# A change to a kernel

A Trainium2 kernel in raw Bass. Each change is traced through the code before it is run; then its result is given, and at the end why.

## The inputs

From the reference program:

~~~python
D_MODEL = 1024
BATCH = 1
SEQ = 256
DEPTH = 2
N_MIXERS = 2
N_SSD = (DEPTH + 1) // 2
N_FOX = DEPTH // 2
EPS = 1e-6
SSD_EXPAND = 2
SSD_D_INNER = SSD_EXPAND * D_MODEL
SSD_HEAD_DIM = 64
SSD_HEADS = SSD_D_INNER // SSD_HEAD_DIM
SSD_GROUPS = 4
SSD_HPG = SSD_HEADS // SSD_GROUPS
SSD_STATE = 128
SSD_CONV = 4
SSD_CHUNK = 128
SSD_CONV_DIM = SSD_D_INNER + 2 * SSD_GROUPS * SSD_STATE
SSD_IN_DIM = SSD_D_INNER + SSD_CONV_DIM + SSD_HEADS
FOX_HEAD_DIM = 64
FOX_HEADS = D_MODEL // FOX_HEAD_DIM
FOX_D = FOX_HEADS * FOX_HEAD_DIM
FOX_IN_DIM = 4 * FOX_D + FOX_HEADS
Q_BLOCK = 128
D_FF = 2816
FFN_CONV = 3
DEPTH_2 = 1
N_META = 16
BLOCK = 128
MLA_HEADS = 8
QK_NOPE = 64
QK_ROPE = 32
V_HEAD = 64
Q_LORA = 256
KV_LORA = 128
ROPE_THETA = 10000.0
MLA_WIDTH = MLA_HEADS * V_HEAD
CONV_CH = 512
CONV_K = 31
CONV_WIDTH = CONV_CH
MIX_WIDTH = MLA_WIDTH + CONV_WIDTH
IN_COLS = 2 * CONV_CH + Q_LORA + KV_LORA + QK_ROPE
N_KEYS = 128
N_EXPERTS = N_KEYS * N_KEYS
PEER_HEADS = 8
def setup_inputs(seed=0):
    out = dict(first_inputs(seed))
    for name, value in second_inputs(seed + 1).items():
        if name != "x":
            out[name + "_2"] = value
    return out
def setup_inputs(seed=0):
    import zlib
    import numpy as np
    out = dict(_drawn_inputs(seed))
    spreads = {}
    factors = {'mix_norm_g': 3.358,
     'ffn_norm_g': 4.5,
     'ssd_conv_b': 3.243,
     'ssd_norm_g': 4.706,
     'fox_q_norm_g': 8.0,
     'fox_k_norm_g': 8.0,
     'ffn_conv_b': 6.569,
     'g_mix_norm_2': 3.02,
     'g_q_2': 5.916,
     'g_kv_2': 3.88,
     'conv_b_2': 3.1,
     'g_conv_ln_2': 13.636,
     'b_conv_ln_2': 13.439,
     'g_out_attn_2': 16.05,
     'g_out_conv_2': 16.586,
     'g_ffn_norm_2': 32.053,
     'g_final_2': 7.969}
    for name, (base, spread) in spreads.items():
        noise = np.random.default_rng([zlib.crc32(name.encode()), seed]).standard_normal(out[name].shape)
        drawn = base * np.exp(spread * noise) if base else spread * noise
        out[name] = __import__('jax').numpy.asarray(drawn.astype(out[name].dtype))
    for name, factor in factors.items():
        out[name] = (out[name] * factor).astype(out[name].dtype)
    return out
~~~

## The kernel

This version passes the check below. Parts that the changes do not touch are left out, as marked.

~~~python
import math
import numpy as np
import concourse.bass as bass
from concourse import mybir
F32 = mybir.dt.float32
F32R = mybir.dt.float32r
BF16 = mybir.dt.bfloat16
U32 = mybir.dt.uint32
I32 = mybir.dt.int32
ACT = mybir.ActivationFunctionType
ALU = mybir.AluOpType
AX = mybir.AxisListType
P = 128
D = 1024
KC = D // P
SEQ = 256
META = 16
T2 = META + SEQ
NT = SEQ // P
EPS = 1e-6
# ... lines 21 to 24 left out
HEADS = 32
# ... lines 26 to 29 left out
FH = 16
# ... lines 31 to 42 left out
U_SOUT = U_Z + 8
U_FFN0 = U_SOUT + 8
FFN_UNITS = FT + FT // 2
U_FQ = U_FFN0 + FFN_UNITS
U_FOUT = U_FQ + 16
U_FFN1 = U_FOUT + 4
U_CQ = U_FFN1 + FFN_UNITS
U_CKV = U_CQ + 1
U_CONV = U_CKV + 1
U_MOUT = U_CONV + 4
U_WQ = U_MOUT + 4
U_PEER = U_WQ + 4
PAIRS = NKEY // 2
RING = 3
GT = 4
GROUPS_OF_TOKENS = SEQ // GT
HALF = UNIT // 2
EXP_AT = 20
LISTS_AT = 26
GATES_AT = LISTS_AT + 2
GATES_END = GATES_AT + GROUPS_OF_TOKENS // 2
# ... lines 64 to 69 stand in the diff
for _name, _k in (("mix0", 8), ("ffn0", 8), ("mix1", 8), ("ffn1", 8), ("mix2", 8), ("ffn2", 8),
                  ("sconv", XBC_TILES * 5), ("snorm", 16), ("fconv0", FT * 4), ("fconv1", FT * 4),
                  ("cconv", CT * 32), ("gout", 8), ("gq", 2), ("gkv", 1), ("final", 8), ("fqk", 2)):
    COLS[_name] = _n
    _n += _k
NCOLS = _n
ROWS = {}
_n = 0
for _name, _k in (("dtb", HEADS), ("alog", HEADS), ("dskip", HEADS), ("bf", FH),
                  ("lng", 512), ("lnb", 512)):
    ROWS[_name] = _n
    _n += _k
NROWS = _n
class Chain:
    def __init__(self, eng, sem):
        self.eng, self.sem, self.n = eng, sem, 0
    def lag(self, ins):
        self.n += 1
        ins.then_inc(self.sem, 1)
        if self.n > 1:
            self.eng.wait_ge(self.sem, self.n - 1)
# ... lines 91 to 96 left out
def build(nc, A, out):
    base = (nc.sbuf_base + 63) // 64 * 64
    place = {"at": base}
    def sb(name, shape, dt=F32, at=None):
        size = int(np.prod(shape[1:])) * (2 if dt == BF16 else 4)
        size = (size + 31) // 32 * 32
        off = place["at"] if at is None else at
        t = nc.alloc_sbuf_tensor_at(name, shape, dt, offset=off)
# ... lines 105 to 127 left out
    xc = sb("xc", [P, KC, SEQ], F32R, at=xh_at)
    xcl = sb("xcl", [P, KC, SEQ], F32R, at=xh_at + KC * SEQ * 4)
# ... lines 130 to 138 left out
    xn = sb("xn", [P, NT, D])
    oh = sb("oh", [P, 2, 2, SEQ], F32R)
    ol = sb("ol", [P, 2, 2, SEQ], F32R)
    tmp = [sb(f"tmp{i}", [P, 512]) for i in range(4)]
    ones = sb("ones", [P, P])
    tri = sb("tri", [P, P])
    identb = sb("identb", [P, P], BF16)
    negm = sb("negm", [P, T2], BF16)
    cols = sb("cols", [P, NCOLS])
    rrow = sb("rrow", [P, T2])
    rc = sb("rc", [P, 8])
# ... lines 150 to 167 left out
    sz = tmp[2], tmp[3]
    def first_half(g, t):
        return sz[t][:, 0:256] if g % 2 == 0 else tmp[0][:, t * 256:(t + 1) * 256]
    wdt = sb("wdt", [P, KC, HEADS], at=xn_at + 8192 - 0)
    wdth = sb("wdth", [P, KC, HEADS], F32R, at=xn_at + 8192 + 1024)
    wdtl = sb("wdtl", [P, KC, HEADS], F32R, at=xn_at + 8192 + 2048)
    dtv = sb("dtv", [P, 12, NT, HEADS], at=xn_at)
    sum_rows = sb("sum_rows", [P, SEQ], BF16, at=xn_at + 7168)
    head_at = sb("head_at", [P, HEADS], BF16, at=xn_at + 7680)
# ... lines 177 to 182 left out
    fq = sb("fq", [P, NT, FH, DA])
    fk = sb("fk", [P, NT, FH, DA])
    fv = sb("fv", [P, NT, D])
    fg = sb("fg", [P, NT, D])
# ... lines 187 to 189 left out
    fst = sb("fst", [P, 8, NT, FH])
    gqk = sb("gqk", [P, 1])
    wf = sb("wf", [P, KC, FH])
    wfh = sb("wfh", [P, KC, FH], F32R)
    wfl = sb("wfl", [P, KC, FH], F32R)
# ... lines 195 to 215 left out
    w2 = sb("w2", [P, KC, 2])
# ... lines 217 to 259 left out
    hf = sb("hf", [P, NT, D], at=gates_at)
    gfin = sb("gfin", [P, D], at=gates_at + 8192)
    fo = sb("fo", [P, NT, D], at=gates_at + 16384)
    ps = nc.alloc_psum_tensor("ps", [P, 8, 512], F32)
    def gate_half(b, part):
        return ps[:, 4 + 2 * b:6 + 2 * b, :].rearrange("p q (t h j) -> p j (q t) h", t=2, h=2)[:, :, :, part]
    h_save = nc.dram_tensor("h_save", (P, NT * D), F32, kind="Internal").ap()
# ... lines 267 to 283 left out
    def bc(ap, axis, shape):
        return ap.unsqueeze(axis).broadcast_to(shape)
# ... lines 286 to 298 left out
    def three(pe, o, ah, al, bh, bl, start, stop):
        pe.matmul(o, ah, bh, start=start, stop=False)
        pe.matmul(o, ah, bl, start=False, stop=False)
        return pe.matmul(o, al, bh, start=False, stop=stop)
    def pe_a(pe, s, outs, x=None, ready=None, middle=None):
        xh_, xl_ = x or (xc[:], xcl[:])
        wh, wl = cv3(hi[s][:]), cv3(lo[s][:])
        for f in range(2):
            for k in range(KC):
# ... lines 308 to 311 left out
                m = three(pe, outs[f], wh[:, k, f * P:(f + 1) * P], wl[:, k, f * P:(f + 1) * P],
                          xh_[:, k, :], xl_[:, k, :], k == 0, k == KC - 1)
        m.then_inc(unit_used, 1)
    def pe_b(pe, s, outs, width=256, x=None, ready=None, middle=None):
        wh, wl = cv3(hi[s][:]), cv3(lo[s][:])
        for i, (o, c, m_, *other) in enumerate(outs):
            xh_, xl_ = other[0] if other else x or (xc, xcl)
            if middle is not None and i == 1:
                middle()
            for k in range(KC):
                if ready is not None and i == 0 and k % 2 == 0:
                    pe.wait_ge(x_ready, ready + k // 2 + 1)
                m = three(pe, o, xh_[:, k, c:c + m_], xl_[:, k, c:c + m_], wh[:, k, 0:width], wl[:, k, 0:width],
                          k == 0, k == KC - 1)
        m.then_inc(unit_used, 1)
    def pe_w(pe, s, bh, bl, first_k, last_k, upper=None):
        wh = hi[s][:].rearrange("p (a b) -> p a b", a=2)
        wl = lo[s][:].rearrange("p (a b) -> p a b", a=2)
        for c in range(KC):
# ... lines 331 to 333 left out
            for kk in range(2):
                m = three(pe, o, wh[:, kk, c * P:(c + 1) * P], wl[:, kk, c * P:(c + 1) * P], bh[:, kk, :], bl[:, kk, :],
# ... lines 336 to 361 left out
    def act_norm(act, k, g, pending, xh_=None):
        xh_ = xc[:] if xh_ is None else xh_
# ... lines 364 to 375 left out
    def rsqrt(v, chain, dst, src, n, x=None, y=None, t=None, eps=None):
        m_, w = dst.shape[0], dst.shape[1]
# ... lines 378 to 381 left out
        elif src is not None:
            chain(v.tensor_scalar(x, src, 1.0 / n, EPS, ALU.mult, ALU.add))
# ... lines 384 to 405 left out
    def dve_norm(v, k, g, used, xh_=None, xl_=None):
        xh_ = xc[:] if xh_ is None else xh_
        xl_ = xcl[:] if xl_ is None else xl_
# ... lines 409 to 428 left out
    def dve_rows(v, k):
        v.wait_ge(ssq_mm, k + 1)
        rsqrt(v, chain_v, rrow[:, META:], ps[:, 2, 0:SEQ], D, tmp[0][:, 0:SEQ], ps[:, 2, SEQ:2 * SEQ], tmp[0][:, SEQ:2 * SEQ])
    def dve_cols(v, k):
        v.wait_ge(ssq_mm, k + 1)
        rsqrt(v, chain_v, rc[:, 0:NT], ps[:, 3, 0:NT], D, rs[:, 0, 0:NT], ps[:, 3, 16:18], rs[:, 2, 0:NT])
# ... lines 435 to 504 left out
    ct_mm, ln_ready, ln_silu = (sem(n) for n in ("ct_mm", "ln_ready", "ln_silu"))
# ... lines 506 to 515 left out
    def _(sp):
# ... lines 517 to 604 left out
    def _(pool):
# ... lines 606 to 611 left out
        chain(g.tensor_copy(identb[:], ident[:]))
        chain(g.memset(negm[:], 0.0))
        chain(g.affine_select(negm[:, T2 - P:], negm[:, T2 - P:], [[-1, P]], ALU.is_ge, -1e30, base=0, channel_multiplier=1))
# ... lines 615 to 632 left out
        def skip(i):
# ... lines 634 to 636 left out
            g.tensor_tensor(y_tm[:, c, cut].rearrange("p (a b) -> p a b", a=HPG), x_tm[:, c, cut].rearrange("p (a b) -> p a b", a=HPG),
                            bc(heads, 2, [P, HPG, HD]), ALU.mult).then_inc(skip_made, 1)
# ... lines 639 to 641 left out
        for i in range(8):
            skip(i)
            if i >= 1:
                u = U_Z + 2 + i
                pool.wait_ge(hi_done, u + 1)
                second(u % RING).then_inc(lo_done, 1)
        lows(U_Z + 10, U_PEER)
        with nc.gpsimd.Fori(0, PAIRS // 2) as i:
            for q in range(4):
                part = slice((q % 2) * HALF, (q % 2 + 1) * HALF)
                pool.wait_ge(e_hi_done, i * 4 + (q + 1))
                g.tensor_tensor(lo[q // 2][:, part], raw[q // 2][:, part], hi[q // 2][:, part].bitcast(F32),
                                ALU.subtract).then_inc(u_lo_done, 1)
    def chain_a(ins):
        chains["a"](ins)
    def chain_v(ins):
        chains["v"](ins)
    @block.tensor
    def _(pe):
        def dt_rows():
            pe.wait_ge(dt_split, 1)
# ... lines 663 to 670 stand in the diff
            for c in range(NT):
                pe.matmul(ps[:, 5, c * HEADS:(c + 1) * HEADS], tri[:], dtv[:, 1, c, :], start=True, stop=True)
            pe.matmul(ps[:, 5, 2 * HEADS:3 * HEADS], ones[:], dtv[:, 1, 0, :], start=True, stop=True)
            for c in range(NT):
                for part in range(3):
                    m = pe.matmul(ps[part * HEADS:(part + 1) * HEADS, 5, (c + 1) * P:(c + 2) * P], dtv[:, 1, c, :], tri[:],
                                  start=True, stop=True)
            m.then_inc(acs_mm, 1)
        def xs_turn(v):
            pe.wait_ge(xbc_silu, 4 + v + 1)
            pe.wait_ge(xs_evac, max(v, 1))
            if v >= 2:
                pe.wait_ge(xdt_made, v - 1)
            for c in range(NT):
                for f in range(2):
                    m = pe.transpose(ps[:, 2 + v % 2, (c * 2 + f) * P:(c * 2 + f + 1) * P],
                                     xsf[v % 2][:, f, c * P:(c + 1) * P], ident[:])
            m.then_inc(xs_filled, 1)
        def first_unit():
            wh, wl = cv3(hi[0][:]), cv3(lo[0][:])
            for _ in range(WARM):
                pe.matmul(ps[:, 7, 0:P], ones[:], ident[:], start=True, stop=True)
            pe.wait_ge(hi_done, 1)
            for k in range(KC):
                if k % 2 == 0:
                    pe.wait_ge(x_ready, k // 2 + 1)
                pe.matmul(ps[:, 0, 0:SEQ], wh[:, k, 0:P], xc[:, k, :], start=k == 0, stop=False)
                pe.matmul(ps[:, 0, 0:SEQ], wh[:, k, 0:P], xcl[:, k, :], start=False, stop=False)
            pe.wait_ge(lo_done, 1)
            for k in range(KC):
                pe.matmul(ps[:, 0, 0:SEQ], wl[:, k, 0:P], xc[:, k, :], start=False, stop=k == KC - 1)
            for k in range(KC):
                if k == 4:
                    pe_squares(pe, 0, True, True)
                m = three(pe, ps[:, 0, SEQ:2 * SEQ], wh[:, k, P:2 * P], wl[:, k, P:2 * P], xc[:, k, :], xcl[:, k, :],
                          k == 0, k == KC - 1)
            m.then_inc(unit_used, 1)
        def ssd():
# ... lines 709 to 735 left out
            def rowbc(i):
# ... lines 737 to 740 left out
                for q in range(2):
                    pe.matmul(ps[:, 4 + q, :], negm[:, T2 - P:], bc(identb[:], 1, [P, 4, P]), start=True, stop=False)
                    for r in range(4 * q, 4 * q + 4):
                        hd = g * HPG + r
                        m = pe.matmul(ps[:, 4 + q, (r % 4) * P:(r % 4 + 1) * P], head_at[0:3 * HEADS, hd:hd + 1].broadcast_to([3 * HEADS, P]),
                                      sum_rows[0:3 * HEADS, c * P:(c + 1) * P], start=False, stop=r % 4 == 3)
# ... lines 747 to 789 left out
        def ffn(l, u0):
# ... lines 791 to 796 left out
                    pe.wait_ge(f_read, j + (b - 1))
                first = isinstance(j, int) and j == 0
                pe_a(pe, slot, [ps[:, par, 0:SEQ], ps[:, par, SEQ:2 * SEQ]], ready=4 * k if first else None,
                     middle=(lambda: pe_squares(pe, k, True, False)) if first else None)
            def down(n, half, u, slot, first_k, last_k):
                pe.wait_ge(hi_done, u + 1)
                pe.wait_ge(lo_done, u + 1)
                pe.wait_ge(f_hid, n * 2 + (b + 2))
                pair = slice(2 * half, 2 * half + 2)
                if first_k:
                    pe.wait_ge(h_kept, 4 * k)
                pe_w(pe, slot, hdh[:, pair], hdl[:, pair], first_k, last_k)
            def turn(i, half, first_k):
                up(i * 2, i * 3 + (u0 - 1), 0, (u0 + 2) % RING)
                up(i * 2 + 1, i * 3 + u0, 1, u0 % RING)
                down(i - 1, 1 - half, i * 3 + (u0 + 1), (u0 + 1) % RING, first_k, False)
            up(0, u0, 0, u0 % RING)
            up(1, u0 + 1, 1, (u0 + 1) % RING)
            turn(1, 1, True)
            turn(2, 0, False)
            with nc.tensor.Fori(1, FT // 4) as q:
# ... lines 818 to 823 stand in the diff
                if n >= 2:
                    pe.wait_ge(t_evac, n - 1)
                b = (5, 0)[n % 2]
                for t in range(NT):
                    pe.transpose(ps[0:DA, b, t * P:(t + 1) * P], fq[:, t, n, :], ident[:])
                for t in range(NT):
                    m = pe.transpose(ps[0:DA, b, (2 + t) * P:(3 + t) * P], fk[:, t, n, :], ident[:])
                m.then_inc(t_filled, 1)
            def scores(n):
                pe.wait_ge(t_evac, n + 1)
                if n >= 2:
                    pe.wait_ge(s_exp, n - 1)
                b = 2 + n % 2
                qt = qkt[n % 2][:].rearrange("p a b -> p (a b)")
                k0, n0, n1 = SEQ, P, 2 * P
                pe.matmul(ps[:, b, 0:n0], qt[0:DA, 0:P], qt[0:DA, k0:k0 + n0], start=True, stop=False)
                pe.matmul(ps[:, b, 0:n0], identb[:], negm[:, T2 - n0:], start=False, stop=True)
                pe.matmul(ps[:, b, n0:n0 + n1], qt[0:DA, P:2 * P], qt[0:DA, k0:k0 + n1], start=True, stop=False)
                pe.matmul(ps[:, b, n0:n0 + n1], identb[:], negm[:, T2 - n1:], start=False, stop=True).then_inc(s_mm, 1)
            def turn_p(n):
                pe.wait_ge(s_exp, n + 1)
# ... lines 845 to 862 left out
                pe.wait_ge(b_evac, 7)
                turn(1)
                scores(0)
            for n in range(16):
                unit_wait(pe, U_FQ + n)
                if 2 <= n < 6:
                    pe.wait_ge(b_evac, n - 1)
                elif 6 <= n < 14:
                    pe.wait_ge(qk_norm, n - 5)
                elif n >= 14:
                    pe.wait_ge(b_evac, n - 9)
                if n == 15:
                    pe.wait_ge(qk_norm, 8)
                    turn(0)
                pe_b(pe, (U_FQ + n) % RING, [(ps[:, n % 2, t * 256:(t + 1) * 256], t * P, P) for t in range(NT)],
                     ready=8 if n == 0 else None, middle=first_heads if n == 15 else None)
                if n == 0:
                    pe_squares(pe, 2, False, True)
                if n == 1:
                    pe.wait_ge(wf_split, 1)
                    pe.wait_ge(rc_ready, 2)
# ... lines 884 to 891 stand in the diff
                    pe.matmul(ps[:, 5, 0:FH], tri[:], fst[:, 2, 0, :], start=True, stop=True)
                    pe.matmul(ps[:, 5, FH:2 * FH], ones[:], fst[:, 2, 0, :], start=True, stop=False)
                    pe.matmul(ps[:, 5, FH:2 * FH], tri[:], fst[:, 2, 1, :], start=False, stop=True).then_inc(cum_mm, 1)
            def fill(n):
                pe.wait_ge(o_gated, n + 1)
                if n >= 2:
                    pe.wait_ge(o_ready, 8 + n - 1)
                for kk in range(2):
                    for t in range(NT):
                        c = (2 * n + kk) * P
                        m = pe.transpose(ps[:, n % 2, (kk * 2 + t) * P:(kk * 2 + t + 1) * P], xn[:, t, c:c + P], ident[:])
                m.then_inc(o_filled, 1)
            def out_unit(n):
                unit_wait(pe, U_FOUT + n)
                pe.wait_ge(o_ready, 8 + n + 1)
                pe_w(pe, (U_FOUT + n) % RING, oh[:, n % 2], ol[:, n % 2], n == 0, n == 3, (o_evac, 4) if n == 0 else None)
            for n in range(H):
                if n + 1 < H:
                    scores(n + 1)
# ... lines 911 to 916 stand in the diff
                    values(n - 1)
            pe.wait_ge(t_evac, H)
            fill(0)
            fill(1)
            values(H - 1)
            out_unit(0)
            for n in range(1, 4):
                if n + 1 < 4:
                    fill(n + 1)
                out_unit(n)
        def mla():
            unit_wait(pe, U_CQ)
            def square_sums():
                pe.matmul(ps[0:META, 3, 8:9], hms[:], ones[:, 0:1], start=True, stop=True)
                for c in range(KC):
                    if c % 2 == 0:
# ... lines 933 to 939 stand in the diff
            unit_wait(pe, U_CKV)
            pe_b(pe, U_CKV % RING, [(ps[0:META, 1, 0:160], 0, META, (xmh, xml))] +
                 [(ps[:, 1, (1 + t) * 160:(2 + t) * 160], META + t * P, P) for t in range(NT)], width=160, x=(xh, xl))
            def conv_unit(n):
                unit_wait(pe, U_CONV + n)
                if n == 0:
                    pe.wait_ge(h_kept, 16)
                if n >= 2:
                    pe.wait_ge(c_read, n - 1)
                b = 4 + 2 * (n % 2)
                pe_a(pe, (U_CONV + n) % RING, [ps[:, b, 0:T2], ps[:, b + 1, 0:T2]], x=(xh[:], xl[:]))
            pe.wait_ge(row_diag, 1)
            pe.matmul(ps[:, 2, 0:META], ones[0:META, :], dgm[0:META, :], start=True, stop=True)
            for t in range(NT):
                pe.matmul(ps[:, 2, META + t * P:META + (t + 1) * P], ones[:], tmp[0][:, t * P:(t + 1) * P], start=True, stop=True)
            for t in range(NT):
                m = pe.matmul(ps[:, 3, t * P:(t + 1) * P], ones[:], tmp[0][:, (2 + t) * P:(3 + t) * P], start=True, stop=True)
            m.then_inc(row_bc, 1)
            conv_unit(0)
            conv_unit(1)
            pe.wait_ge(lat_n, 1)
            for k in range(2):
                for t in range(NT):
                    m = pe.transpose(ps[:, 2, (k * 2 + t) * P:(k * 2 + t + 1) * P], tmp[1][:, t * 256 + k * P:t * 256 + (k + 1) * P], ident[:])
            m.then_inc(lat_f, 1)
            pe.wait_ge(lat_n, 2)
            pe.transpose(ps[:, 3, 0:META], tmp[2][0:META, 0:P], ident[0:META, 0:META])
            for t in range(NT):
                m = pe.transpose(ps[:, 3, META + t * P:META + (t + 1) * P], tmp[2][:, (1 + t) * P:(2 + t) * P], ident[:])
# ... lines 969 to 1004 left out
            h0 = FH
# ... lines 1006 to 1012 left out
            def scores(n):
# ... lines 1014 to 1018 left out
                for t in range(NT):
# ... lines 1020 to 1023 left out
                    m = pe.matmul(ps[:, b, c:c + width], identb[:], negm[:, T2 - width:], start=False, stop=True)
# ... lines 1025 to 1052 left out
            taps(4)
            for n in range(MH):
                if n + 1 < MH:
                    scores(n + 1)
                if n + 2 < MH:
                    turn(n + 2)
                taps(1)
                turn_p(n)
                if n >= 1:
                    values(n - 1)
            values(MH - 1)
            taps(CONV_K)
            def fill(n):
                if n >= 2:
                    pe.wait_ge(o_ready, 12 + n - 1)
                for kk in range(2):
                    for t in range(NT):
                        c = (2 * n + kk) * P
                        m = pe.transpose(ps[:, 2 + n % 2, (kk * 2 + t) * P:(kk * 2 + t + 1) * P], mix[:, t, c:c + P], ident[:])
                m.then_inc(o_filled, 1)
            def out_unit(n):
# ... lines 1074 to 1079 stand in the diff
            pe.wait_ge(conv_done, 1)
            for t in range(NT):
                for c in range(CT):
                    m = pe.transpose(ps[:, t, c * P:(c + 1) * P], ca[:, c, t * P:(t + 1) * P], ident[:])
# ... lines 1084 to 1089 stand in the diff
            out_unit(2)
            out_unit(3)
        def routing():
            for n in range(4):
                unit_wait(pe, U_WQ + n)
                if n >= 2:
                    pe.wait_ge(wq_evac, n - 1)
                pe_a(pe, (U_WQ + n) % RING, [ps[:, n % 2, 0:SEQ], ps[:, n % 2, SEQ:2 * SEQ]], x=(xdh[:], xdl[:]),
                     ready=20 if n == 0 else None, middle=(lambda: pe_squares(pe, 5, True, True)) if n == 0 else None)
            pe.wait_ge(wq_evac, 4)
            pe.wait_ge(keys_in, 32)
            pe.wait_ge(rc_ready, 4)
            for n in range(NT * PH // 2):
                t, q = n // 4, n % 4
                if n >= 2:
                    pe.wait_ge(sc_evac, n - 1)
                for r in range(2):
                    hd = 2 * q + r
                    m = pe.matmul(ps[:, 2 + n % 2, r * 256:(r + 1) * 256], qp[:, hd, t * P:(t + 1) * P], keys[:, hd, :],
                                  start=True, stop=True)
                m.then_inc(sc_mm, 1)
# ... lines 1111 to 1116 left out
        def experts():
# ... lines 1118 to 1127 left out
            def u_half(m, s, f):
# ... lines 1129 to 1134 left out
                for k in range(KC):
                    mm = three(pe, ps[:, s, f * SEQ:(f + 1) * SEQ], wh[:, k, :], wl[:, k, :],
                               xc[:, k, :], xcl[:, k, :], k == 0, k == KC - 1)
# ... lines 1138 to 1171 left out
            def v_pair(m, s, first, last):
                pe.wait_ge(w_ready, m + 1)
                for f in range(2):
# ... lines 1175 to 1177 left out
                    for t in range(NT):
                        for n in range(2):
                            c = f * HALF + n * 512
                            mm = three(pe, ps[:, 4 + 2 * t + n, :], wgh[s][:, f, t * P:(t + 1) * P], wgl[s][:, f, t * P:(t + 1) * P],
# ... lines 1182 to 1201 left out
    def _(act):
# ... lines 1203 to 1208 left out
        s.activation(dtv[:, 8, 0, 0:1], ones[:, 0:1], ACT.Copy)
        act.wait_ge(gain_loaded, 16)
        for q in range(4):
            act.wait_ge(x_loaded[q], 16)
            act_split(act, q, 0, COLS["mix0"], lambda c: h[:, c, :], xc[:])
# ... lines 1214 to 1224 left out
        def ssd():
# ... lines 1226 to 1229 left out
            for u in range(12):
                if u == 3:
                    softplus_neg(dtv[:, 2], dtv[:, 3], dtv[:, 4], magnitudes, 1, dt_e, dt_ln)
                    act.wait_ge(rows_loaded, 16)
                    sig_a(s.activation(dtv[:, 5, 0, :], rows[:, ROWS["alog"]:ROWS["alog"] + HEADS], ACT.Exp), da_exp)
                if u == 7:
                    act.wait_ge(acs_ready, 1)
                    s.activation(dtv[:, 8, 0, :], dtv[:, 7, 0, :], ACT.Exp)
                    sig_a(s.activation(dtv[:, 9], dtv[:, 6], ACT.Exp), acs_e)
# ... lines 1239 to 1254 left out
            def z_out(n):
# ... lines 1256 to 1264 left out
                for t in range(NT):
                    dst = sz[t][:, 256:512] if n % 2 else first_half(g, t)
                    ins = s.activation(dst, src[:, t, :], ACT.Silu, scale=rc[:, t:t + 1])
# ... lines 1268 to 1274 left out
            def exps(i):
# ... lines 1276 to 1279 left out
                for r in range(HPG):
                    hd = g * HPG + r
                    ins = s.activation(dec[1 - i % 2][:, r, :], ps[:, 4 + r // 4, (r % 4) * P:(r % 4 + 1) * P], ACT.Exp,
                                       bias=dtv[:, 10, c, hd:hd + 1])
                sig_a(ins, dec_ready)
            def state_input(g):
# ... lines 1286 to 1288 left out
                for r in range(HPG):
                    hd = g * HPG + r
                    ins = s.activation(xdst[:, r, :], xdt[:, 0, hd * HD:(hd + 1) * HD], ACT.Copy, scale=dtv[:, 8, 0, hd:hd + 1])
# ... lines 1292 to 1339 left out
        def fox():
# ... lines 1341 to 1362 left out
            for n in range(16):
# ... lines 1364 to 1372 left out
                if 4 <= n < 12:
# ... lines 1374 to 1376 left out
                    for t in range(NT):
                        ins = s.activation(ps[:, 2 + q % 2, t * 256:(t + 1) * 256], src[:, t, :], ACT.Square, scale=rc[:, t:t + 1])
                    sig_a(ins, q_squares)
                else:
                    dst, fn = (fg, ACT.Sigmoid) if n < 4 else (fv, ACT.Copy)
                    for t in range(NT):
                        ins = s.activation(dst[:, t, sl], src[:, t, :], fn, scale=rc[:, t:t + 1])
                    sig_a(ins, b_evac)
                act_after(act, U_FQ + n)
                if n == 2:
                    softplus_neg(ps[:, 6, 0:2 * FH].rearrange("p (a b) -> p a b", a=2), fst[:, 4], fst[:, 5], magnitudes, 2, f_e, f_l)
            for n in range(FH):
                exps(n)
                if n + 2 < FH:
# ... lines 1391 to 1398 left out
        def mla():
            def square(q):
                act.wait_ge(x_ready, 16 + q + 1)
                s.activation(tmp[q][:], ps[:, 4 + q, :], ACT.Square).then_inc(sq_done, 1)
# ... lines 1403 to 1417 left out
            s.activation(dgm[0:META, :], ident[0:META, 0:META], ACT.Copy, scale=rc[0:META, 2:3])
            for q, r in enumerate((0, 1, 3, 4)):
                ins = s.activation(tmp[0][:, q * P:(q + 1) * P], ident[:], ACT.Copy, scale=rc[:, r:r + 1])
# ... lines 1421 to 1423 left out
            for t in range(NT):
                sig_a(s.activation(tmp[3][:, 0:256], ps[:, 0, t * 256:(t + 1) * 256], ACT.Square, scale=rc[:, t:t + 1],
# ... lines 1426 to 1429 left out
            for i in range(3):
                m_ = META if i == 0 else P
                r = rc[0:META, 2:3] if i == 0 else rc[:, i - 1:i]
                sig_a(s.activation(tmp[3][0:m_, 256:256 + P], ps[0:m_, 1, i * 160:i * 160 + P], ACT.Square, scale=r,
                             accum_out=mst[0:m_, (44, 42, 43)[i]:(45, 43, 44)[i]]), lat_ssq)
                act.wait_ge(lat_ssq, 3 + i)
            def conv_gate(n):
# ... lines 1437 to 1439 left out
                sig_a(s.activation(tmp[3][:, 0:T2], ps[:, 5 + 2 * (n % 2), 0:T2], ACT.Sigmoid), c_sig)
# ... lines 1441 to 1450 left out
            for i in range(3):
# ... lines 1452 to 1461 left out
                sig_a(s.activation(mk[0:m_, i, :, NOPE:QD], bc(kr[0:m_, i, :], 1, [m_, MH, ROPE]), ACT.Copy), ukv_evac)
            h0 = FH
# ... lines 1464 to 1490 left out
            def squares(half, done):
                for t in range(NT):
                    src = mix[:, t, 0:512] if half == 0 else ps[:, t, :]
                    chain_a(s.activation(tmp[3][:], src, ACT.Square,
# ... lines 1495 to 1510 left out
            for t in range(NT):
                act.wait_ge(ln_ready, t + 1)
# ... lines 1513 to 1527 left out
        def routing():
# ... lines 1529 to 1532 left out
            for n in range(4):
# ... lines 1534 to 1536 left out
                if n == 1:
                    for q in range(4):
                        act.wait_ge(x_scaled, q + 1)
                        for c in (2 * q, 2 * q + 1):
                            ins = s.activation(xc[:, c, :], new_h(c), ACT.Copy)
# ... lines 1542 to 1546 left out
            for n in range(NT * PH // 2):
                t, q = n // 4, n % 4
                act.wait_ge(sc_mm, n + 1)
                sig_a(s.activation(sc[:, t, 4 * q:4 * q + 4, :].rearrange("p a b -> p (a b)"), ps[:, 2 + n % 2, :], ACT.Copy,
                                   scale=rc[:, t:t + 1]), sc_evac)
# ... lines 1552 to 1629 left out
    def _(v):
        chains["v"] = Chain(v, dve_c)
        ch = chain_v
        RH = lambda name, n: rows[:, ROWS[name]:ROWS[name] + n]
        def log1p_parts(e, l, d, q):
            ch(v.tensor_scalar(d, e, 1.0, -1.0, ALU.add, ALU.add))
            ch(v.tensor_scalar(q, d, 0.0, None, ALU.is_equal))
            ch(v.tensor_tensor(l, l, q, ALU.add))
            ch(v.tensor_tensor(d, d, q, ALU.add))
            ch(v.reciprocal(d, d))
            ch(v.tensor_tensor(l, l, d, ALU.mult))
            ch(v.tensor_tensor(l, l, e, ALU.mult))
        def ssd():
            v.wait_ge(gain_loaded, 16)
            for q in range(4):
                v.wait_ge(x_loaded[q], 16)
                dve_low(v, q, 0, COLS["mix0"], lambda c: h[:, c, :], xc[:], xcl[:])
            v.wait_ge(hi_done, 1)
            v.tensor_tensor(lo[0][:], raw[0][:], hi[0][:].bitcast(F32), ALU.subtract).then_inc(lo_done, 1)
            v.wait_ge(wdt_loaded, 16)
            ch(v.tensor_copy(wdth[:], wdt[:]))
            sig_v(v.tensor_tensor(wdtl[:], wdt[:], wdth[:].bitcast(F32), ALU.subtract), dt_split)
            dve_acc(v, 0)
            dve_rows(v, 0)
            dve_cols(v, 0)
            def dt_first():
# ... lines 1656 to 1662 stand in the diff
            def dt_finish():
                v.wait_ge(dt_ln, 1)
                log1p_parts(dtv[:, 2], dtv[:, 3], dtv[:, 4], dtv[:, 11])
                ch(v.scalar_tensor_tensor(dtv[:, 0], dtv[:, 10], 0.0, dtv[:, 3], ALU.max, ALU.add))
                v.wait_ge(da_exp, 1)
                ch(v.scalar_tensor_tensor(dtv[:, 1], dtv[:, 0], -1.0, bc(dtv[:, 5, 0, :], 1, [P, NT, HEADS]), ALU.mult, ALU.mult))
                chain_mark(v, da_ready)
            def acs():
                v.wait_ge(acs_mm, 1)
                ch(v.tensor_copy(dtv[:, 6], ps[:, 5, 0:64].rearrange("p (a b) -> p a b", a=2)))
                ch(v.tensor_tensor(dtv[:, 7, 0, :], ps[:, 5, 64:96], dtv[:, 6, 0, :], ALU.subtract))
                ch(v.tensor_scalar(dtv[:, 10], ps[:, 5, 0:64].rearrange("p (a b) -> p a b", a=2), -1.0, None, ALU.mult))
                three_h = slice(0, 3 * HEADS)
                sums = ps[three_h, 5, P:3 * P]
                second, third = slice(HEADS, 2 * HEADS), slice(2 * HEADS, 3 * HEADS)
                v.wait_ge(consts, 1)
                ch(v.tensor_tensor(head_at[three_h], identb[three_h, 0:HEADS], identb[three_h, HEADS:2 * HEADS], ALU.add))
                ch(v.tensor_tensor(head_at[three_h], head_at[three_h], identb[three_h, 2 * HEADS:3 * HEADS], ALU.add))
                ch(v.tensor_copy(sum_rows[three_h], sums))
                ch(v.tensor_tensor(sums, sums, sum_rows[three_h], ALU.subtract))
                ch(v.tensor_copy(sum_rows[second], ps[second, 5, P:3 * P]))
# ... lines 1684 to 1687 left out
            def make_xdt(n):
                v.wait_ge(xs_evac, n + 2)
                sig_v(v.tensor_tensor(xdt[:, :, n * 256:(n + 1) * 256].rearrange("p t (a b) -> p t a b", a=4),
                                      ps[:, 2 + n % 2, :].rearrange("p (t a b) -> p t a b", t=2, a=4),
                                      dtv[:, 0, :, 4 * n:4 * n + 4].unsqueeze(3).broadcast_to([P, NT, 4, HD]), ALU.mult), xdt_made)
            w0 = COLS["sconv"]
            for u in range(12):
# ... lines 1695 to 1704 left out
                ch(v.tensor_tensor(both, both, bc(rrow[:, META:], 1, [P, 2, SEQ]), ALU.mult))
# ... lines 1706 to 1722 left out
            def scale_group(g, bank):
                r, y, eps = (ps[:, bank, 256 + 8 * i:258 + 8 * i] for i in range(3))
                ch(v.memset(eps, EPS))
# ... lines 1726 to 1732 left out
            def add_y(i):
# ... lines 1734 to 1738 left out
                if c == 1:
                    v.wait_ge(yoff_mm, g + 1)
                    ch(v.tensor_tensor(tmp[1][:].rearrange("p (a b) -> p a b", a=HPG), ps[:, 7, :].rearrange("p (a b) -> p a b", a=HPG),
                                       bc(dtv[:, 9, 1, hsl(g)], 2, [P, HPG, HD]), ALU.mult))
                    ch(v.tensor_tensor(yg, yg, tmp[1][:], ALU.add))
# ... lines 1744 to 1760 left out
            for i, (g, c) in enumerate(CORE):
# ... lines 1762 to 1765 left out
                sig_v(v.tensor_tensor(dec[1 - i % 2][:], dec[1 - i % 2][:], bc(ps[:, 2, c * P:(c + 1) * P], 1, [P, HPG, P]), ALU.mult), m_ready)
# ... lines 1767 to 1772 left out
        def ffn(l, u0):
# ... lines 1774 to 1779 left out
            def tile(j, par, half, used):
# ... lines 1781 to 1787 left out
                v.tensor_tensor(both, both, bc(rrow[:, META:], 1, [P, 2, SEQ]), ALU.mult).then_inc(f_chain, 1)
# ... lines 1789 to 1807 left out
        def meta_split():
            g1, g2 = COLS["final"], COLS["mix2"]
            ch(v.tensor_tensor(gmix[:], cols[:, g1:g1 + KC], cols[:, g2:g2 + KC], ALU.mult))
            ch(v.memset(w2[:, :, 0], 1.0))
            ch(v.tensor_tensor(w2[:, :, 1], cols[:, g1:g1 + KC], cols[:, g1:g1 + KC], ALU.mult))
            v.wait_ge(meta_loaded, 16)
            ch(v.tensor_tensor(hmt[:], hm[:], hm[:], ALU.mult))
            ch(v.tensor_reduce(hms[:], hmt[:].rearrange("p a b -> p b a"), AX.X, ALU.add))
            ch(v.tensor_tensor(hmt[:], hm[:], bc(cols[:, g2:g2 + KC], 2, [P, KC, META]), ALU.mult))
            ch(v.tensor_copy(xmh[:], hmt[:]))
            ch(v.tensor_tensor(xml[:], hmt[:], xmh[:].bitcast(F32), ALU.subtract))
        def fox():
            H = FH
            st = stat[:, 32:128]
            dve_norm(v, 2, COLS["mix1"], U_FFN0 + FFN_UNITS)
            dve_acc(v, 2)
            v.wait_ge(wf_loaded, 16)
            ch(v.tensor_copy(wfh[:], wf[:]))
            sig_v(v.tensor_tensor(wfl[:], wf[:], wfh[:].bitcast(F32), ALU.subtract), wf_split)
            dve_cols(v, 2)
            gc = COLS["fqk"]
            ch(v.memset(gqk[:], 1.0))
            ch(v.scalar_tensor_tensor(gqk[0:HD], cols[0:HD, gc:gc + 1], HD ** -0.5, cols[0:HD, gc + 1:gc + 2], ALU.mult, ALU.mult))
            ch(v.memset(fq[:, :, :, HD], 1.0))
            ch(v.memset(fk[:, :, :, HD + 1], 1.0))
            pair = lambda c: ps[:, 6, c:c + 2 * FH].rearrange("p (a b) -> p a b", a=2)
# ... lines 1834 to 1840 stand in the diff
            v.wait_ge(f_l, 1)
            e, l, d = pair(0), fst[:, 4], fst[:, 6]
            q_, d2, l2 = pair(64), pair(96), pair(128)
            ch(v.tensor_scalar(d, e, 1.0, -1.0, ALU.add, ALU.add))
            ch(v.tensor_scalar(q_, d, 0.0, None, ALU.is_equal))
            ch(v.tensor_tensor(l, l, q_, ALU.add))
            ch(v.tensor_tensor(d2, d, q_, ALU.add))
            ch(v.reciprocal(d2, d2))
            ch(v.tensor_tensor(l, l, d2, ALU.mult))
            ch(v.tensor_tensor(l2, l, e, ALU.mult))
            ch(v.scalar_tensor_tensor(fst[:, 2], fst[:, 0], 0.0, l2, ALU.min, ALU.subtract))
            chain_mark(v, cum_in)
            for q in range(8):
                dst, part = (fq, fk)[q // 4], q % 4
                eight = lambda c: ps[:, 4, c:c + 8].rearrange("p (a b) -> p a b", a=2)
                x8, t8, r8 = (rs[:, i, 0:8].rearrange("p (a b) -> p a b", a=2) for i in range(3))
                v.wait_ge(q_squares, q + 1)
                sig_v(v.tensor_reduce(eight(0), ps[:, 2 + q % 2, :].rearrange("p (t a b) -> p t a b", t=2, a=4), AX.X, ALU.add), b_sq)
                ch(v.tensor_scalar(rs[:, 0, 0:8], ps[:, 4, 0:8], 1.0 / HD, EPS, ALU.mult, ALU.add))
                rsqrt(v, ch, ps[:, 4, 32:40], None, HD, rs[:, 0, 0:8], ps[:, 4, 16:24], rs[:, 1, 0:8])
                ch(v.tensor_tensor(r8, eight(32), bc(rc[:, 0:NT], 2, [P, NT, 4]), ALU.mult))
                sig_v(v.tensor_tensor(dst[:, :, 4 * part:4 * part + 4, 0:HD], ps[:, q % 2, :].rearrange("p (t a b) -> p t a b", t=2, a=4),
                                      r8.unsqueeze(3).broadcast_to([P, NT, 4, HD]), ALU.mult), qk_norm)
                if q == 3:
                    v.wait_ge(cum_mm, 1)
                    cum = ps[:, 5, 0:2 * FH].rearrange("p (a b) -> p a b", a=2)
# ... lines 1867 to 1892 left out
                    o = xn[:, t, q * 256:(q + 1) * 256]
                    ins = v.tensor_tensor(o, o, fg[:, t, q * 256:(q + 1) * 256], ALU.mult)
                sig_v(ins, o_gated)
            maxes(0)
            for n in range(H):
                if n + 1 < H:
                    maxes(n + 1)
                turned(n)
                if n % 4 == 1 and n >= 5:
                    outs(n // 4 - 1)
                if n == 3:
                    meta_split()
            out_split(v, 0, None, U_FOUT, 8, (0, 1))
            out_split(v, 1, None, U_FOUT, 8, (0, 1))
            outs(3)
            out_split(v, 2, None, U_FOUT, 8, (0, 1))
            out_split(v, 3, None, U_FOUT, 8, (0, 1))
        def mla():
            dve_norm(v, 4, gmix, U_FFN1 + FFN_UNITS, xh[:, :, META:], xl[:, :, META:])
            ch(v.memset(hc[:, :, 0:HCW - T2], 0.0))
            x5, t5 = rs[:, 0, 0:5], rs[:, 2, 0:5]
# ... lines 1914 to 1924 stand in the diff
            x6, t6 = rs[:, 0, 0:5], rs[:, 2, 0:5]
            ch(v.memset(x6, 1.0))
            v.wait_ge(row_bc, 1)
            ch(v.tensor_copy(rrow[:], ps[:, 2, 0:T2]))
            ch(v.tensor_copy(acc_f[:], ps[:, 3, 0:SEQ]))
            e5 = ps[:, 3, 320:325]
            ch(v.memset(e5, EPS))
            v.wait_ge(lat_ssq, 5)
            ch(v.scalar_tensor_tensor(x6[:, 0:2], mst[:, 40:42], 1.0 / 256, e5[:, 0:2], ALU.mult, ALU.add))
            ch(v.scalar_tensor_tensor(x6[:, 2:4], mst[:, 42:44], 1.0 / P, e5[:, 2:4], ALU.mult, ALU.add))
            ch(v.scalar_tensor_tensor(x6[0:META, 4:5], mst[0:META, 44:45], 1.0 / P, e5[0:META, 4:5], ALU.mult, ALU.add))
            rsqrt(v, ch, mst[:, 40:45], None, P, x6, ps[:, 3, 300:305], t6)
            for t in range(NT):
                ch(v.tensor_scalar(tmp[1][:, t * 256:(t + 1) * 256], ps[:, 0, t * 256:(t + 1) * 256], mst[:, 40 + t:41 + t], rc[:, t:t + 1], ALU.mult, ALU.mult))
            chain_mark(v, lat_n)
            for i in range(3):
                m_ = META if i == 0 else P
                q = (44, 42, 43)[i]
                r = rc[0:META, 2:3] if i == 0 else rc[:, i - 1:i]
                ch(v.tensor_scalar(tmp[2][0:m_, i * P:(i + 1) * P], ps[0:m_, 1, i * 160:i * 160 + P], mst[0:m_, q:q + 1], r, ALU.mult, ALU.mult))
            chain_mark(v, lat_n)
# ... lines 1946 to 1957 left out
            def conv_gate(n):
# ... lines 1959 to 1961 left out
                sig_v(v.tensor_tensor(two, two, bc(rrow[:], 1, [P, 2, T2]), ALU.mult), c_scaled)
                v.wait_ge(c_sig, n + 1)
                sig_v(v.tensor_tensor(hc[:, n, HCW - T2:], tmp[3][:, 0:T2], ps[:, b, 0:T2], ALU.mult), c_read)
# ... lines 1965 to 1974 left out
            for i in range(3):
                m_ = META if i == 0 else P
                r = rc[0:META, 2:3] if i == 0 else rc[:, i - 1:i]
# ... lines 1978 to 1983 left out
            ch(v.tensor_tensor(cqt[:], ps[:, 2, :].rearrange("p (a b) -> p a b", a=2), bc(cols[:, g0:g0 + 2], 2, [P, 2, SEQ]), ALU.mult))
# ... lines 1985 to 1992 left out
            for t in range(NT):
# ... lines 1994 to 1996 left out
                t1, t3 = (eight(tmp[2][:, q * P:(q + 1) * P]) for q in range(2))
                cosv, sinv = (bc(ps[:, 0, 384 + (2 + 2 * t + q) * 16:384 + (3 + 2 * t + q) * 16], 1, [P, MH, 16]) for q in range(2))
# ... lines 1999 to 2007 left out
            H, h0 = MH, FH
# ... lines 2009 to 2033 left out
            ch(v.memset(a2, EPS))
# ... lines 2035 to 2068 left out
            ch(v.memset(l2, EPS))
            rsqrt(v, ch, r, ag[:, :, 1], 1, rs[:, 0, 0:2], ps[:, 3, 0:2], rs[:, 2, 0:2], l2)
            for t in range(NT):
                m = ps[:, t, :]
                ch(v.scalar_tensor_tensor(m, m, ag[:, t, 0:1], RH("lng", 512), ALU.subtract, ALU.mult))
                sig_v(v.scalar_tensor_tensor(m, m, r[:, t:t + 1], RH("lnb", 512), ALU.mult, ALU.add), ln_ready)
            c2 = ps[:, 2, 8:10]
            ch(v.memset(c2, EPS))
# ... lines 2077 to 2083 left out
        def routing():
# ... lines 2085 to 2096 left out
            for q in range(4):
                v.wait_ge(x_hi, 24 + q + 1)
                v.wait_ge(x_scaled, q + 1)
                for c in (2 * q, 2 * q + 1):
                    ins = v.tensor_tensor(xcl[:, c, :], new_h(c), xc[:, c, :].bitcast(F32), ALU.subtract)
# ... lines 2102 to 2134 left out
            sig_v(v.tensor_tensor(tvf, tvf, bc(stat[:, 16:32], 2, [P, NT * PH, TOPK]), ALU.subtract), tv_sub)
# ... lines 2136 to 2142 left out
            ch(v.tensor_tensor(tvf, tvf, bc(stat[:, 16:32], 2, [P, NT * PH, TOPK]), ALU.mult))
# ... lines 2144 to 2153 left out
        def experts():
# ... lines 2155 to 2225 left out
            rsqrt(v, ch, stat[:, 4:6], stat[:, 0:2], D)
# ... lines 2227 to 2237 left out
def kernel(**inputs):
# ... lines 2239 to 2243 left out
    def by_rows(w):
        return w.reshape(-1, 2, P, D).transpose(0, 2, 1, 3).reshape(-1, P, UNIT)
    def paired(w, half):
        return w.reshape(D, 2, half // P, P).transpose(0, 2, 1, 3).reshape(D, 2 * half)
# ... lines 2248 to 2253 left out
    w2 = a["w_in_2"][0]
    lat = np.concatenate([w2[:, 1024:1440], np.zeros((D, 96), w2.dtype)], axis=1)
# ... lines 2256 to 2265 left out
    conv = lambda w, b: np.concatenate([w, b[None]], axis=0).reshape(w.shape[0] + 1, -1, P).transpose(2, 1, 0).reshape(P, -1)
# ... lines 2267 to 2278 left out
    vt = a["peer_v_2"][0].reshape(P, NKEY, D).transpose(1, 0, 2)
    arrays = {
# ... lines 2281 to 2283 left out
        "w_conv": by_columns(paired(w2[:, :1024], 512)), "w_lat": by_columns(lat),
# ... lines 2285 to 2294 left out
    A = {k: nc.dram_tensor(f"in_{k}", v.shape, F32, kind="ExternalInput").ap() for k, v in arrays.items()}
    out = nc.dram_tensor("out_0", (1, SEQ, D), F32, kind="ExternalOutput").ap()
# ... lines 2297 to 2299 left out
~~~

## The check

Each version is built for the chip and then run in the instruction-level simulator with its race detector on. The run must end, and the outputs must be finite and agree with the reference within bounds. A version can fail by a data race, a semaphore race, a deadlock, NaN or inf, wrong values, a read of memory that it has not written, or a refusal by the build. The simulator fills memory that was never written with NaN and refuses most reads of bytes that still belong to an earlier tile. The race detector takes semaphore waits and drains, with what follows from them, as order. Queue order serves between TensorE's matmuls and transposes, except in the row-tile case below; on another engine it does not order a compute instruction's write after an earlier compute instruction's read, whatever the distance. It also counts as data races, when nothing orders them, two engines on one PSUM bank and 32-partition quadrant, reads included; two matmuls from different row tiles of one tiling mode into one bank and quadrant; and two Pool instructions in which different Q7 cores both read or both write the same 16 partitions, the cores being counted from each operand's start partition. A wait on an engine's compute instruction covers its earlier compute instructions. Most reads of SBUF or PSUM bytes last written under another tensor's name are refused, padding included.

## Change 1, to the kernel above

~~~diff
--- before.py
+++ after.py
@@ -64,6 +64,7 @@
 V_HALF = NKEY
 WARM = 24
 STORES_A = 48
+SPREAD = 7
 FOX_ORDER = [12, 13, 14, 15, 0, 1, 2, 3, 4, 5, 6, 7, 8, 9, 10, 11]
 COLS = {}
 _n = 0
@@ -663,8 +664,9 @@
             for t in range(NT):
                 for k in range(KC):
                     c = t * P
-                    m = three(pe, ps[:, 4, t * HEADS:(t + 1) * HEADS], xc[:, k, c:c + P], xcl[:, k, c:c + P],
-                              wdth[:, k, :], wdtl[:, k, :], k == 0, k == KC - 1)
+                    o = ps[:, 4, t * SPREAD * HEADS:(t + 1) * SPREAD * HEADS].rearrange("p (a b) -> p a b", a=SPREAD)
+                    wide = [bc(w[:, k, :], 1, [P, SPREAD, HEADS]) for w in (wdth, wdtl)]
+                    m = three(pe, o, xc[:, k, c:c + P], xcl[:, k, c:c + P], *wide, k == 0, k == KC - 1)
             m.then_inc(dt_mm, 1)
         def cumsum():
             pe.wait_ge(da_ready, 1)
@@ -818,6 +820,9 @@
                 turn(q * 2 + 1, 1, False)
                 turn(q * 2 + 2, 0, False)
             down(FT // 2 - 1, 0, u0 + FFN_UNITS - 1, (u0 + FFN_UNITS - 1) % RING, False, True)
+        def keep_warm(o, n):
+            for _ in range(n):
+                pe.matmul(o, identb[:], negm[:, 0:o.shape[1]], start=True, stop=True)
         def fox():
             H = FH
             def turn(n):
@@ -884,8 +889,10 @@
                     for t in range(NT):
                         for k in range(KC):
                             c = t * P
-                            m = three(pe, ps[:, 3, 64 + t * FH:64 + (t + 1) * FH], xc[:, k, c:c + P], xcl[:, k, c:c + P],
-                                      wfh[:, k, :], wfl[:, k, :], k == 0, k == KC - 1)
+                            at = 64 + t * 2 * SPREAD * FH
+                            o = ps[:, 3, at:at + 2 * SPREAD * FH].rearrange("p (a b) -> p a b", b=FH)
+                            wide = [bc(w[:, k, :], 1, [P, 2 * SPREAD, FH]) for w in (wfh, wfl)]
+                            m = three(pe, o, xc[:, k, c:c + P], xcl[:, k, c:c + P], *wide, k == 0, k == KC - 1)
                     m.then_inc(f_mm, 1)
                 if n == 6:
                     pe.wait_ge(cum_in, 1)
@@ -911,6 +918,7 @@
                 if n + 2 < H:
                     turn(n + 2)
                 if n == 0:
+                    keep_warm(ps[:, 4, 384:512], 52)
                     pe.wait_ge(b_evac, 8)
                 turn_p(n)
                 if n >= 1:
@@ -933,7 +941,8 @@
                         pe.wait_ge(sq_done, 16 + c // 2 + 1)
                     for t in range(NT):
                         at = (c % 2) * SEQ + t * P
-                        m = pe.matmul(ps[:, 2 + t, 0:2], tmp[c // 2][:, at:at + P], w2[:, c, :], start=c == 0, stop=c == KC - 1)
+                        m = pe.matmul(ps[:, 2 + t, 384:512].rearrange("p (a b) -> p a b", b=2), tmp[c // 2][:, at:at + P],
+                                      bc(w2[:, c, :], 1, [P, P // 2, 2]), start=c == 0, stop=c == KC - 1)
                 m.then_inc(ssq_mm, 1)
             pe_b(pe, U_CQ % RING, [(ps[:, 0, t * 256:(t + 1) * 256], META + t * P, P) for t in range(NT)], x=(xh, xl), ready=16,
                  middle=square_sums)
@@ -1074,6 +1083,7 @@
                 unit_wait(pe, U_MOUT + n)
                 pe.wait_ge(o_ready, 12 + n + 1)
                 pe_w(pe, (U_MOUT + n) % RING, oh[:, n % 2], ol[:, n % 2], n == 0, n == 3)
+            keep_warm(ps[:, 2, 0:SEQ], 11)
             pe.wait_ge(mix_a, 1)
             fill(0)
             fill(1)
@@ -1084,6 +1094,7 @@
                 m.then_inc(ct_mm, 1)
             out_unit(0)
             out_unit(1)
+            keep_warm(ps[:, 3, 0:SEQ], 28)
             pe.wait_ge(mix_c, 1)
             fill(2)
             fill(3)
@@ -1656,7 +1667,7 @@
                 v.wait_ge(dt_mm, 1)
                 v.wait_ge(rows_loaded, 16)
                 for t in range(NT):
-                    ins = v.scalar_tensor_tensor(dtv[:, 10, t, :], ps[:, 4, t * HEADS:(t + 1) * HEADS], rc[:, t:t + 1], RH("dtb", HEADS), ALU.mult, ALU.add)
+                    ins = v.scalar_tensor_tensor(dtv[:, 10, t, :], ps[:, 4, t * SPREAD * HEADS:(t * SPREAD + 1) * HEADS], rc[:, t:t + 1], RH("dtb", HEADS), ALU.mult, ALU.add)
                 ch(ins)
                 ch(v.tensor_scalar(dtv[:, 11], dtv[:, 10], -1.0, None, ALU.mult))
                 sig_v(v.tensor_tensor(dtv[:, 4], dtv[:, 10], dtv[:, 11], ALU.max), magnitudes)
@@ -1834,7 +1845,8 @@
             v.wait_ge(h_kept, 8)
             v.wait_ge(f_mm, 1)
             for t in range(NT):
-                ins = v.scalar_tensor_tensor(pair(32)[:, t, :], ps[:, 3, 64 + t * FH:64 + (t + 1) * FH], rc[:, t:t + 1], RH("bf", FH), ALU.mult, ALU.add)
+                at = 64 + t * 2 * SPREAD * FH
+                ins = v.scalar_tensor_tensor(pair(32)[:, t, :], ps[:, 3, at:at + FH], rc[:, t:t + 1], RH("bf", FH), ALU.mult, ALU.add)
             ch(ins)
             ch(v.tensor_copy(fst[:, 0], pair(32)))
             sig_v(v.scalar_tensor_tensor(fst[:, 5], pair(32), -1.0, fst[:, 0], ALU.mult, ALU.max), magnitudes)
@@ -1914,11 +1926,11 @@
             ch(v.memset(x5, 1.0))
             v.wait_ge(ssq_mm, 5)
             for t in range(NT):
-                ch(v.tensor_scalar(x5[:, 3 + t:4 + t], ps[:, 2 + t, 0:1], 1.0 / D, EPS, ALU.mult, ALU.add))
-            for t in range(NT):
-                ch(v.tensor_scalar(t5[:, t:t + 1], ps[:, 2 + t, 0:1], EPS / D, EPS * EPS, ALU.mult, ALU.add))
-            for t in range(NT):
-                ch(v.scalar_tensor_tensor(x5[:, t:t + 1], ps[:, 2 + t, 1:2], 1.0 / D, t5[:, t:t + 1], ALU.mult, ALU.add))
+                ch(v.tensor_scalar(x5[:, 3 + t:4 + t], ps[:, 2 + t, 384:385], 1.0 / D, EPS, ALU.mult, ALU.add))
+            for t in range(NT):
+                ch(v.tensor_scalar(t5[:, t:t + 1], ps[:, 2 + t, 384:385], EPS / D, EPS * EPS, ALU.mult, ALU.add))
+            for t in range(NT):
+                ch(v.scalar_tensor_tensor(x5[:, t:t + 1], ps[:, 2 + t, 385:386], 1.0 / D, t5[:, t:t + 1], ALU.mult, ALU.add))
             ch(v.tensor_scalar(x5[0:META, 2:3], ps[0:META, 3, 8:9], 1.0 / D, EPS, ALU.mult, ALU.add))
             rsqrt(v, ch, rc[:, 0:5], None, D, x5, ps[:, 3, 16:21], t5)
             chain_mark(v, rc_ready)
~~~

### Trace

1. Hunks in diff order.
 - `SPREAD = 7`: a new constant.
 - `dt_rows`: output in bank 4 grows from 32 to 224 columns per t; moving operands `wdth`, `wdtl` are broadcast to [128, 7, 32].
 - `keep_warm(o, n)`: n matmuls of `identb` by `negm[:, 0:o.shape[1]]`, each with start and stop.
 - Fox gate rows: bank 3, columns 64 + t*224, 224 wide, moving operand [128, 14, 16].
 - Fox n == 0: 52 dummy matmuls into `ps[:, 4, 384:512]`.
 - `square_sums`: `ps[:, 2 + t, 384:512]`, `w2` broadcast to [128, 64, 2].
 - `mla` tail: 11 dummies into `ps[:, 2, 0:256]` before the `mix_a` wait, and 28 into `ps[:, 3, 0:256]` before the `mix_c` wait.
 - In three hunks Vector reads move to the new columns.

2. `dt_rows` shapes. For t = 0 the output is columns 0:224; for t = 1 it is 224:448, inside the 512 of one bank. `rearrange` with a=7 gives [128, 7, 32], and the moving operand has the same shape with a zero step in the middle. Copy 0 is columns t*224 to t*224+32. The reader takes `t * SPREAD * HEADS:(t * SPREAD + 1) * HEADS`, that is 0:32 and 224:256. These agree. The start at t = 1 clears the bank's written-bits, but t = 0's sum has had its last matmul (k = 7) and is only read afterwards. `dt_mm` still follows the last matmul. No conflict appears in the printed lines.

3. Fox gate rows. t = 0: 64:288; t = 1: 288:512, exactly to the bank's end. a = 14, b = 16, and 14*16 = 224. The reader uses `at:at + FH`, so 64:80 and 288:304, copy 0 each time. Does it hit the row statistics in `ps[:, 3, 0:NT]` and 16:18? PE waits `rc_ready` 2 first, and those columns lie below 64. Activation later writes Squares into the whole of bank 3, from unit n = 5. It passes the softplus at n = 2 first, which is given `magnitudes` and 2, a signal the Vector engine gives after its bank 3 reads. The wider columns add no new party there.

4. `keep_warm` operands. `identb` [128, 128] and `negm` [128, 272] are BF16 in SBUF, written by Pool and used by PE since the SSD part. `o.shape[1]` is 128 or 256. For 128 the columns are zeros; for 256 they include -1e30 in the triangle, which is finite. Each destination is rewritten by a later start or a transpose before use, as far as the printed lines go.

5. Fox dummies in bank 4. The Vector q loop uses `ps[:, 4, 0:8]`, 16:24 and 32:40. Is it done? At n == 15 PE executes `pe.wait_ge(qk_norm, 8)`, and the eighth `qk_norm` is the last instruction of q = 7, after its chained bank 4 accesses. The dummies come later on PE. Printed Vector lines after that loop name no bank 4 access; `turn_p`, `maxes` and `turned` are left out in part. So the printed accesses are ordered.

6. `square_sums`. Output 384:512 is 128 columns as [128, 64, 2], the moving operand likewise; column 384 is the plain sum and 385 the weighted one. The reads at 384:385 and 385:386 match. t = 0 lies in bank 2 and t = 1 in bank 3, so the two interleaved accumulation groups do not clear each other's bits. The `hms` matmul in bank 3, column 8, is complete before the start at c = 0. The Vector scratch 16:21 does not overlap 384:512 and comes after `ssq_mm` 5. The values hold.

7. First tail dummy: bank 2 before `mix_a`. The Vector lines that make `mix_a`, with the address of `a2` ("`memset(a2, EPS)`"), are left out. Whether they touch bank 2 cannot be settled from print.

8. Second tail dummy: bank 3 before `mix_c`. PE order is: fill(0) into bank 2, fill(1) into bank 3, `conv_done` wait, transposes of `ca` into banks 0 and 1 with `ct_mm`, out_unit(0), out_unit(1), then 28 matmuls into `ps[:, 3, 0:256]`, and only then `pe.wait_ge(mix_c, 1)`. What does the Vector engine do in bank 3 in that span? The layer norm has
`rsqrt(v, ch, r, ag[:, :, 1], 1, rs[:, 0, 0:2], ps[:, 3, 0:2], rs[:, 2, 0:2], l2)`.
Its y argument is `ps[:, 3, 0:2]`, scratch in bank 3, on all four quadrants, inside the dummies' columns 0:256. The body of `rsqrt` is left out in part, but it is handed y as working space.

9. Is the dummy ordered after that `rsqrt`? Its result feeds the normalisation of `m = ps[:, t, :]`, the transposed conv data, so its statistics follow `ct_mm`, and hence follow fill(1). Last PE waits before the dummies: out_unit(1) has `unit_wait(pe, U_MOUT + 1)` and `pe.wait_ge(o_ready, 14)`. The fourteenth `o_ready` tells that fill(1)'s bank 3 was split into `oh`/`ol`. That split must read column 0:2 of bank 3 before the `rsqrt` overwrites it; otherwise the passing code would have corrupted its own data. So the increment to 14 stands before the `rsqrt` in the Vector order and says nothing of its completion.

10. Could `unit_wait` close it? It waits on the weight split of `U_MOUT + 1`, whose ring slot was last used by `U_CONV + 2` (three units earlier), long before. The exact Activation lines are left out, but nothing printed ties that split to `ln_ready`. The wait that did cover the bank, `mix_c`, now stands after the dummies. In the earlier code fill(3) into bank 3 came after it.

11. Opposite order: does the Vector engine wait for the dummies? They carry no increment, and the Vector engine needs only `ct_mm`, which is earlier on PE. So neither side waits for the other. The PSUM page of the Trainium skill says a TensorE write and a VectorE access in one bank and quadrant at once raise a collision; it asks for semaphores by bank and quadrant. Here even the columns 0:2 coincide. A landed dummy would also put 0 over the `rsqrt` scratch, but the unordered pair comes first.

12. Weighing. The widened products, their readers and the fox dummies hold in the printed lines. The bank 2 dummy stays open on hidden lines. The bank 3 dummy against the layer norm's `ps[:, 3, 0:2]` has no order in either direction. The forecast is a data race on PSUM bank 3 between PE's second tail `keep_warm` and the Vector `rsqrt`; the remaining doubt is a hidden wait in `unit_wait`.

Verdict before the run: it fails with a data race (chance of passing: 14 in 100).

### Result

The version failed with a data race.

~~~text
PsumBankConflict: PSUM bank conflict (core 0): PE WRITE(ps) and the earlier DVE READ(ps) both use PSUM bank 3, partitions 0-31, and nothing orders them: the earlier instruction is DVE instruction #1179 and engine PE is only synchronized with DVE instructions through #1163.
Prior Instruction I-12049 : DVE TensorScalarPtr wait:S[dve_chain]>=580 out=[dt.float32@stat_50_set+32:[[128, 128], [1, 2]]] in=[dt.float32@rs_82_set+64:[[96, 128], [1, 2]], 1.5, dt.float32@ps_set+1536:[[4096, 128], [1, 2]]] op0=AluOpType.add reverse0=False op1=AluOpType.mult reverse1=False apply_transpose=False is_tensor_scalar_addr=False is_scalar_tensor_tensor=True is_tensor_tensor_scan=False negate_second_output=False  update:S[dve_chain]++1
Current Instruction I-6489 :  PE Matmult out=[dt.float32@ps_set+1536:[[4096, 128], [1, 256]]] in=[dt.bfloat16@negm_77_set:[[272, 128], [1, 256]], dt.bfloat16@identb_76_set:[[128, 128], [1, 128]]] start_tensor_calc=True stop_tensor_calc=True tile_size=(128, 128) tile_position=(0, 0) 
  Fil
~~~

## Trying a fix

Steps 8 to 11 found it. The PE write at ps+1536, 256 wide, is `keep_warm(ps[:, 3, 0:SEQ], 28)`; DVE #1179, reading the same address, is likely the last line of the layer norm's `rsqrt`. PE is synchronized only through #1163. Banks 4 to 7 hold PE's open output sums, so adding zeros there needs no new wait.

~~~diff
--- before.py
+++ after.py
@@ -821,7 +821,7 @@
                 turn(q * 2 + 2, 0, False)
             down(FT // 2 - 1, 0, u0 + FFN_UNITS - 1, (u0 + FFN_UNITS - 1) % RING, False, True)
-        def keep_warm(o, n):
+        def keep_warm(o, n, fresh=True):
             for _ in range(n):
-                pe.matmul(o, identb[:], negm[:, 0:o.shape[1]], start=True, stop=True)
+                pe.matmul(o, identb[:], negm[:, 0:o.shape[1]], start=fresh, stop=fresh)
         def fox():
             H = FH
@@ -1095,5 +1095,5 @@
             out_unit(0)
             out_unit(1)
-            keep_warm(ps[:, 3, 0:SEQ], 28)
+            keep_warm(ps[:, 4, 0:P], 56, False)
             pe.wait_ge(mix_c, 1)
             fill(2)
~~~

The dummies leave bank 3 and join the sum that `out_unit(1)` leaves open in bank 4, which only PE should touch until `out_unit(3)`. Columns 0:128 of `negm` are zero, and without a start the written-bits stay, so each dummy adds zero. The count of 56 keeps the column total. The risk is the hidden output address in `pe_w`; `square(q)` reading `ps[:, 4 + q, :]` supports banks 4 to 7. A pass is likely. Chance of passing: 89 in 100.

The patched version passed the check.

The run confirms that the 56 dummies in bank 4 race with nothing and keep the values within bounds; no chip ran the patched version. This cures the fault without new order. 56 times 128 columns equals 28 times 256, so the volume stays, in twice as many matmuls. That bank 4 holds an open sum was inferred, since the output line of `pe_w` is left out; no run tested the other hunks alone.

## Why change 1 failed

The rule, stated by the check and by the PSUM page of the Trainium skill, is that two engines may not be on one bank and quadrant without order. Before the change, `pe.wait_ge(mix_c, 1)` stood ahead of PE's next bank 3 write, in `fill(3)`.

A chip could be harmed: the PSUM page measures collisions and wrong reads, and a dummy landing mid-`rsqrt` would overwrite its scratch. Not run.

The trace in hindsight. Steps 8 to 11 decided it and hold. Step 9 inferred the place of the fourteenth `o_ready` from the passing code being sound, and the message's limit agrees with it. Step 10 leaned on the left-out `unit_wait`; the message settles that no hidden wait orders the pair. Step 7's bank 2 doubt is settled as far as the check goes: the patched version keeps the 11 dummies there. It keeps the fox dummies of steps 4 and 5 too, and they passed with it.

To carry over. When dummy matmuls are put in front of a wait, check whether that wait was what ordered PE after another engine's scratch in the same PSUM bank and quadrant, here a `rsqrt` argument, and whether any earlier wait covers it.
